# A change to a kernel

A Trainium2 kernel in Tile. Each change is traced through the code before it is run; then its result is given, and at the end why.

## The inputs

From the reference program:

~~~python
D_MODEL = 1024
BATCH = 1
SEQ = 1024
DEPTH = 2
GRID_W = 64
CTX_LEN = 256
CHUNK = 64
ROPE_THETA = 10000.0
RET_HEADS = 4
RET_DH = 64
RET_W = RET_HEADS * RET_DH
GLA_HEADS = 4
GLA_DK = 48
GLA_DV = 96
GLA_KW = GLA_HEADS * GLA_DK
GLA_VW = GLA_HEADS * GLA_DV
GLA_RANK = 16
GLA_TAU = 16.0
RWKV_HEADS = 6
RWKV_DH = 64
RWKV_W = RWKV_HEADS * RWKV_DH
RWKV_W_RANK = 64
RWKV_A_RANK = 64
RWKV_G_RANK = 128
MIX_W = RET_W + GLA_VW + RWKV_W
RET_COLS = (RET_W, RET_W, RET_W, RET_W)
GLA_COLS = (GLA_KW, GLA_KW, GLA_VW, GLA_VW, GLA_RANK, GLA_RANK)
RWKV_COLS = (RWKV_W, RWKV_W, RWKV_W, RWKV_W_RANK, RWKV_W_RANK, RWKV_A_RANK, RWKV_G_RANK)
RET_IN = 4 * RET_W
GLA_IN = 2 * GLA_KW + 2 * GLA_VW + 2 * GLA_RANK
RWKV_IN = 3 * RWKV_W + 2 * RWKV_W_RANK + RWKV_A_RANK + RWKV_G_RANK
IN_W = RET_IN + GLA_IN + RWKV_IN
FFN_HIDDEN = -(-8 * D_MODEL // (3 * 256)) * 256
kernel_name = "hybrid_retnet_gla_rwkv7_prefix_dit_block"
_first_inputs = setup_inputs
~~~

The reference program's inputs, by name, type and shape:

~~~text
x: float32 [1, 1024, 1024]
c: float32 [1, 1024]
ctx: float32 [1, 256, 1024]
c_ctx: float32 [1024]
w_mod: float32 [2, 1024, 6144]
b_mod: float32 [2, 6144]
norm_mix_pre: float32 [2, 1024]
norm_mix_post: float32 [2, 1024]
norm_ffn_pre: float32 [2, 1024]
norm_ffn_post: float32 [2, 1024]
w_in: float32 [2, 1024, 3680]
ret_norm: float32 [2, 256]
gla_wa2_f: float32 [2, 16, 192]
gla_ba_f: float32 [2, 192]
gla_wa2_b: float32 [2, 16, 192]
gla_ba_b: float32 [2, 192]
gla_norm: float32 [2, 96]
rw_conv: float32 [2, 3, 1472]
rw_w0_f: float32 [2, 384]
rw_w2_f: float32 [2, 64, 384]
rw_w0_b: float32 [2, 384]
rw_w2_b: float32 [2, 64, 384]
rw_a0: float32 [2, 384]
rw_a2: float32 [2, 64, 384]
rw_g2: float32 [2, 128, 384]
rw_k_k: float32 [2, 384]
rw_k_a: float32 [2, 384]
rw_r_k: float32 [2, 6, 64]
rw_ln_w: float32 [2, 384]
rw_ln_b: float32 [2, 384]
w_out: float32 [2, 1024, 1024]
w_ffn_gate: float32 [2, 1024, 2816]
w_ffn_up: float32 [2, 1024, 2816]
w_ffn_down: float32 [2, 2816, 1024]
~~~

## The kernel

This version passes the check below. Parts that the changes do not touch are left out, as marked.

~~~python
import numpy as np
import concourse.bass as bass
import concourse.tile as tile
from concourse import mybir
F32 = mybir.dt.float32
F32R = mybir.dt.float32r
BF16 = mybir.dt.bfloat16
I32 = mybir.dt.int32
AF = mybir.ActivationFunctionType
ALU = mybir.AluOpType
AX = mybir.AxisListType
PSUM = bass.MemoryType.PSUM
DRAM = bass.MemoryType.DRAM
D = 1024
KT = 8
CTX = 256
SEQ = 1024
TOK = CTX + SEQ
DEPTH = 2
FFN = 2816
HT = FFN // 128
IN_W = 3680
from itertools import chain
EV = 1
XB = 1
HG = 500
WR = 1
WM = 2
MB = 24
HI = 0
OF = 1
GR = 1.1
GB = 4
RB = 2
NB1 = 1
SR = 0
SK = 1
GA = 0
DT = 40
DU = 4
HT_ = 2000
TR = 10
TO = 10
TM = 0
MO = 1
XZ = 0
C2 = 1
NV = 2
PA = 7
NR = 2
AB = 5
HP = 5000,4500,4500
N1, N2 = 2,20
NS = 4
# ... lines 55 to 57 left out
PW = TOK + 1
BLK = [(0, 256), (256, 512), (768, 512)]
PCOL = [0, 257, 769]
VEC = [("norm_mix_pre", 8), ("norm_mix_post", 8), ("norm_ffn_pre", 8), ("norm_ffn_post", 8),
       ("rw_a0", 3), ("rw_k_k", 3), ("rw_k_a", 3), ("rw_r_k", 3), ("rw_ln_w", 3), ("rw_ln_b", 3),
       ("rw_w0_f", 3), ("rw_w0_b", 3), ("b_mod", 48)]
NVEC = sum(k for _, k in VEC)
def rw_where(u):
    ns = [(0, 1), (1, 0)][u // 2] if u < 4 else (u // 2, 11 - u // 2)
    return [(ns[0], u % 2), (ns[1], 1 - u % 2)]
def blk_of(i):
    if i < 2:
        return 0, 128 * i
    if i < 6:
        return 1, 128 * (i - 2)
    return 2, 128 * (i - 6)
def pcol(n):
    return 128 * n + (1 if n >= 2 else 0)
def host_constants():
# ... lines 77 to 124 left out
    c["gdiag"] = np.tile(2.0 * np.eye(64), (2, 1)).astype(f)
# ... lines 126 to 155 left out
class Kern:
    def __init__(self, nc, tc, I, out):
        self.nc, self.tc, self.I, self.out = nc, tc, I, out
        self.uid = 0
        self.table, self.tabled = None, []
        self.modT = {}
    def nm(self, s):
        self.uid += 1
        return f"{s}_{self.uid}"
    def pool(self, name, side=None, bufs=1, space=None):
        kw = dict(name=self.nm(name), bufs=bufs)
        if space is not None:
            kw["space"] = space
        else:
            kw["side"] = side
        if space != DRAM:
            kw["reuse_waits"] = "tile"
        g = self.tc.tile_pool(**kw)
        p = g.__enter__()
        return g, p
    def t(self, p, shape, tag, dt=F32, bufs=1):
        return p.tile(shape, dt, tag=tag, name=self.nm(tag), bufs=bufs)
    def pd(self):
        return self.psd.tile([128, 512], F32, tag="d", name=self.nm("pd"), bufs=self.nd)
    def pm(self):
        return self.psum.tile([128, 512], F32, tag="m", name=self.nm("pm"), bufs=self.banks[1])
    def pn(self):
        return (self.psum if self.banks[1] else self.psr).tile([128, 512], F32, tag="n", name=self.nm("pn"), bufs=self.banks[2])
    def pt(self, tag, bufs):
        return self.psum.tile([128, 512], F32, tag=tag, name=self.nm("p" + tag), bufs=bufs)
    def pr(self, tag, bufs):
        return self.psr.tile([128, 512], F32, tag=tag, name=self.nm("r" + tag), bufs=bufs)
    def open_psum(self, *banks):
        self.banks = (0, *banks)
        self.gpsum, self.psum = self.pool("psum", space=PSUM)
    def open_psd(self, nd=3):
        self.nd = nd
        self.gpsd, self.psd = self.pool("psd", space=PSUM)
        self.pd()
    TABLES = {AF.Exp: "natural_log_exp_and_others", AF.Ln: "natural_log_exp_and_others",
              AF.Tanh: "sigmoid_and_others", AF.Sigmoid: "sigmoid_and_others", AF.Silu: "silu_and_others"}
    def after(self, later, earlier):
        self.tc.add_manual_dep(
            later.ins, earlier.ins.name,
            mybir.DependencyInfo(mybir.DependencyClass.NoSync, mybir.DependencyReason.DATA), reason="table")
    def act(self, out, in_, f, bias=0.0, scale=1.0):
        tb = self.TABLES.get(f)
        if tb is not None and tb != self.table:
            ld = self.nc.scalar.preload_act_table_set(tb)
            for i in self.tabled:
                self.after(ld, i)
            self.table, self.tabled, self.load = tb, [], ld
        if isinstance(bias, str):
            bias = self.bias[bias][: out.shape[0]]
        i = self.nc.scalar.activation(out, in_, f, bias=bias, scale=scale)
        if tb is not None:
            self.after(i, self.load)
            self.tabled.append(i)
        return i
    def mm(self, out, l, r, start=True, stop=True, skip=False):
        return self.nc.tensor.matmul(out, l, r, start=start, stop=stop, skip_group_check=skip)
    def dma(self, out, in_):
        return self.nc.sync.dma_start(out=out, in_=in_)
    def setup(self):
        nc, I = self.nc, self.I
# ... lines 221 to 223 left out
        self.gG, self.G = self.pool("glob", side="left")
        G = self.G
        self.ident = self.t(G, [128, 128], "ident")
        self.dma(self.ident, I["ident"])
        self.ones = self.t(G, [128, 128], "ones")
        self.dma(self.ones, I["ones"])
        self.bones = self.t(G, [128, 128], "bones")
        self.dma(self.bones, I["bones"])
# ... lines 232 to 252 left out
    def vectors(self, l):
        vt = self.t(self.G, [128, NVEC + 36], f"vt{l}")
        self.dma(vt, self.I["vecs"][l])
        V, o = {}, 0
        for name, k in VEC:
            V[name] = vt[:, o:o + k]
            o += k
        V["taps"] = vt[:, o:o + 36].rearrange("p (k c) -> p k c", c=12)
        omka = self.t(self.G, [128, 3], f"omka{l}")
        self.nc.vector.tensor_scalar(omka, V["rw_k_a"], -1.0, 1.0, op0=ALU.mult, op1=ALU.add)
        V["omka"] = omka
        return V
    def silu_c(self):
        self.sc = self.t(self.G, [128, KT, 2], "silc")
        self.dma(self.sc, self.I["cc"])
        self.act(self.sc, self.sc, AF.Silu)
    def mod(self, l, V, p, parts, bufs):
        nc, I = self.nc, self.I
        if l not in self.modT:
            self.modT[l] = self.t(self.G, [128, 48, 2], f"modT{l}")
        mt = self.modT[l]
        for m in parts:
            ps = self.pn()
            for kt in range(KT):
                for hf in range(2):
                    w = self.t(p, [128, 512], "wmod", bufs=bufs)
                    self.dma(w, I["w_mod"][l, 128 * kt:128 * kt + 128, 1024 * m + 512 * hf:1024 * m + 512 * hf + 512])
                    for g in range(2):
                        q = 2 * hf + g
                        self.mm(ps[32 * q:32 * q + 2, 0:256], self.sc[:, kt, :], w[:, 256 * g:256 * g + 256],
                                start=(kt == 0), stop=(kt == KT - 1))
            row = self.t(p, [128, 256], "mrow", bufs=1)
            nc.vector.memset(row, 0.0)
            for g in range(4):
                nc.scalar.copy(row[32 * g:32 * g + 2, :], ps[32 * g:32 * g + 2, 0:256])
            pt = self.pn()
            for q in range(2):
                nc.tensor.transpose(pt[:, 128 * q:128 * q + 128], row[:, 128 * q:128 * q + 128], self.ident)
            bm = V["b_mod"][:, 8 * m:8 * m + 8].rearrange("p (g q) -> p g q", q=2)
            for s in range(2):
                nc.vector.tensor_tensor(
                    mt[:, 8 * m:8 * m + 8, s].rearrange("p (g q) -> p g q", q=2),
                    pt[:, 0:256].rearrange("p (q g r) -> p g q r", g=4, r=32)[:, :, :, s], bm, op=ALU.add)
    def mod_gain(self, l, V, part_scale, gname, add_one):
        nc = self.nc
        o = self.t(self.G, [128, KT, 2], f"gain{l}_{part_scale}")
        mt = self.modT[l][:, 8 * part_scale:8 * part_scale + 8, :]
        g = V[gname]
        for s in range(2):
            if add_one:
                nc.vector.scalar_tensor_tensor(o[:, :, s], mt[:, :, s], 1.0, g, op0=ALU.add, op1=ALU.mult)
            else:
                nc.vector.tensor_tensor(o[:, :, s], mt[:, :, s], g, op=ALU.mult)
        return o
    def rstd(self, x, b, dst, pe=False):
        nc = self.nc
        n = BLK[b][1]
        ps = self.pn()
        if pe:
            for kt in range(KT):
                sq = self.t(self.N, [128, 512], ("nsq", "nacc", "nacc2")[kt % 3], bufs=1)[:, :n]
                self.act(sq, x[:, kt, :], AF.Square)
                self.mm(ps[:, :n], self.ones, sq, start=kt == 0, stop=kt == KT - 1)
        else:
            acc = self.t(self.N, [128, 512], "nacc", bufs=1)[:, :n]
            acc2 = self.t(self.N, [128, 512], "nacc2", bufs=1)[:, :n]
            for kt in range(KT):
                if kt < 2:
                    self.act(acc2 if kt else acc, x[:, kt, :], AF.Square)
                    continue
                sq = self.t(self.N, [128, 512], "nsq", bufs=1)[:, :n]
                self.act(sq, x[:, kt, :], AF.Square)
                if kt % 2 == 0:
                    nc.vector.tensor_tensor(acc, acc, sq, op=ALU.add)
                else:
                    nc.gpsimd.tensor_tensor(acc2, acc2, sq, op=ALU.add)
            nc.vector.tensor_tensor(acc, acc, acc2, op=ALU.add)
            self.mm(ps[:, :n], self.ones, acc)
        self.act(dst, ps[:, :n], AF.Ln, bias="e6", scale=1.0 / D)
        self.act(dst, dst, AF.Exp, scale=-0.5)
    def split_norm(self, x, b, A, B, s, xh, xl, pe=False):
        nc = self.nc
        n = BLK[b][1]
        rs = self.t(self.N, [128, 512], "nrs", bufs=1)[:, :n]
        self.rstd(x, b, rs, pe)
        for kt in range(KT):
            v = self.t(self.N, [128, 512], "nv", bufs=NV)[:, :n]
            (nc.gpsimd if kt % 3 == 2 else nc.vector).tensor_tensor(v, x[:, kt, :], rs, op=ALU.mult)
            self.act(v, v, AF.Identity, bias=B[:, kt, s:s + 1], scale=A[:, kt, s:s + 1])
            nc.vector.tensor_copy(xh[:, kt, :], v)
            e = nc.gpsimd if kt % 2 else nc.vector
            e.tensor_tensor(xl[:, kt, :], v, xh[:, kt, :].bitcast(F32), op=ALU.subtract)
    def norm_here(self, x, b, A, B, s):
        n = BLK[b][1]
        rs = self.t(self.N, [128, 512], "nrs", bufs=1)[:, :n]
        self.rstd(x, b, rs)
        for kt in range(KT):
            (self.nc.gpsimd if kt % 3 == 2 else self.nc.vector).tensor_tensor(x[:, kt, :], x[:, kt, :], rs, op=ALU.mult)
            self.act(x[:, kt, :], x[:, kt, :], AF.Identity, bias=B[:, kt, s:s + 1], scale=A[:, kt, s:s + 1])
    def resid(self, f, b, gp, s, xsrc, xdst, pe=False, px=None):
        nc = self.nc
# ... lines 354 to 358 left out
        for kt in range(KT):
# ... lines 360 to 365 left out
    def xn_tiles(self, blocks):
        xh, xl = {}, {}
        for b in blocks:
            A = self.A2 if b == 2 else self.A01
            xh[b] = self.t(A, [128, KT, BLK[b][1]], f"xh{b}", F32R)
            xl[b] = self.t(A, [128, KT, BLK[b][1]], f"xl{b}", F32R)
        return xh, xl
    def weights(self, p, segs, width):
        nc = self.nc
        nk = 4 if width == 256 else KT
        bufs = 3 if width == 256 else 2
        wh, wl = ([self.t(p, [128, nk, width], f"{x}{width}", F32R, bufs=bufs) for _ in range(KT // nk)] for x in ("whi", "wlo"))
        kr = 4 if width == 256 else KT
        for h in range(width // 128):
            parts = [(max(o, 128 * h), min(o + s.shape[1], 128 * h + 128), o, s) for o, s in segs]
            parts = [x for x in parts if x[0] < x[1]]
            w = slice(128 * h, 128 * h + 128)
            for k0 in range(0, KT, kr):
                raw = self.t(p, [128, kr, 128], "wraw", bufs=2)
                if sum(b - a for a, b, _, _ in parts) < 128:
                    nc.gpsimd.memset(raw, 0.0)
                for a, b, o, s in parts:
                    self.dma(raw[:, :, a - 128 * h:b - 128 * h],
                             s[128 * k0:128 * (k0 + kr), a - o:b - o].rearrange("(k p) c -> p k c", p=128))
# ... lines 390 to 394 left out
    def evac(self, o, ps):
        (self.nc.vector.tensor_copy if EV else self.nc.scalar.copy)(o, ps)
    def dense_cm(self, ps, wh, wl, xh, xl, c0=0):
        for kt in range(KT):
            a, c = wh[kt][:, c0:c0 + 128], wl[kt][:, c0:c0 + 128]
            self.mm(ps, a, xh[:, kt, :], start=(kt == 0), stop=False)
            self.mm(ps, a, xl[:, kt, :], start=False, stop=False)
            self.mm(ps, c, xh[:, kt, :], start=False, stop=(kt == KT - 1))
    def dense_tm(self, ps, wh, wl, xh, xl):
        for kt in range(KT):
            self.mm(ps, xh[:, kt, :], wh[kt], start=(kt == 0), stop=False)
            self.mm(ps, xh[:, kt, :], wl[kt], start=False, stop=False)
            self.mm(ps, xl[:, kt, :], wh[kt], start=False, stop=(kt == KT - 1))
    def rwkv_in(self, l, V, W1, xh, xl, ctx_out):
        nc, I = self.nc, self.I
# ... lines 410 to 413 left out
        for tag, n, bufs in (("u", PW + 2, 2), ("keep", PW + 1, 1), ("c", PW, 4), ("tt", PW, 3), ("lgst", 512, 1), ("vt", 512, 1)):
            self.t(p, [128, n], tag, bufs=bufs)
        def run(gen, k):
            for _ in range(k):
                next(gen, None)
        w_in = I["w_in"][l]
        a2 = self.t(p, [64, 384], "a2")
# ... lines 421 to 432 left out
        NB = [(0, 512), (512, 512), (1024, 257)]
        def col(ct, wh, wl, c0, full, rows=128):
# ... lines 435 to 439 left out
            for b in range(3):
                if b == 0 and not full:
                    nc.gpsimd.memset(u[:, 1:257], 0.0)
                    continue
                n = BLK[b][1]
                ps = self.pd()
                self.dense_cm(ps[:, :n], wh, wl, xh[b], xl[b], c0)
                nc.scalar.copy(u[:rows, PCOL[b] + 1:PCOL[b] + 1 + n], ps[:rows, :n])
# ... lines 448 to 452 left out
            R = slice(0, rows)
            tp = V["taps"]
            self.act(c[R], u[R, 1:PW + 1], AF.Copy, scale=tp[R, 1, ct:ct + 1])
            nc.vector.scalar_tensor_tensor(c[R], u[R, 0:PW], tp[R, 0, ct:ct + 1], c[R], op0=ALU.mult, op1=ALU.add)
            nc.vector.scalar_tensor_tensor(c[R], u[R, 2:PW + 2], tp[R, 2, ct:ct + 1], c[R], op0=ALU.mult, op1=ALU.add)
            return c
        def seg(o, c, w):
            return (o, w_in[:, c:c + w])
        def zeros():
            if l:
                return
            zero = self.t(p, [128, PW], "a", bufs=AB)[:, 0:96]
            nc.gpsimd.memset(zero, 0.0)
            for im in self.XE:
                self.dma(im, zero.unsqueeze(1).to_broadcast([128, 24, 96]))
# ... lines 468 to 471 left out
        def wcol(i):
            if i % 2 == 0:
                segs = []
                for k in range(2):
                    c, w = cols[i + k]
                    segs.append(seg(128 * k, RW0 + c, w))
                    if w < 128:
                        segs.append(seg(128 * k + w, GLA0 + 1152, 32))
                pair[i // 2] = self.weights(W1, segs, 256)
            return (*pair[i // 2], 128 * (i % 2))
# ... lines 482 to 519 left out
        for j in range(3):
# ... lines 521 to 531 left out
            self.act(rn, rn, AF.Ln)
            self.act(rn, rn, AF.Exp, scale=-0.5)
            nc.vector.tensor_tensor(kk, kk, rn, op=ALU.mult)
            self.rw_row(l, 9 + j, kk)
# ... lines 536 to 542 left out
        for j in range(3):
            run(inv, 3)
            rc = col(3 + j, *wcol(6 + 2 * j), ctx_out)
            self.rw_row(l, j, rc)
            run(inv, 4)
# ... lines 548 to 573 left out
        run(inv, 100)
        g.__exit__(None, None, None)
    def rw_heads(self, t, e):
        return t.rearrange("p (j e) x -> p e j x", e=2)[:, e]
    def rw_masked(self, o, ps, m):
        self.nc.vector.tensor_tensor(o, ps, m.unsqueeze(1).to_broadcast([m.shape[0], 3, 64]), op=ALU.mult)
    def rw_P(self, p):
        P = self.t(p, [128, 2, 3, 66], "P")
        self.nc.gpsimd.memset(P[:, 0, :, 0:1], 1.0)
        self.nc.gpsimd.memset(P[:, 1, :, 65:66], 1.0)
        return P
    def rw_row(self, l, i, t, back=False):
        for c0, c1, o in ((0, 4, 0), (4, 20, pcol(2))):
            m = self.OPS[l][:, c0:c1, i, :]
            x = t[:, o:o + 64 * (c1 - c0)].rearrange("p (c x) -> p c x", x=64)
            self.dma(*((x, m) if back else (m, x)))
    def rw_load(self, l, P, X, u):
# ... lines 591 to 594 left out
        for d, (n, c) in enumerate(rw_where(u)):
# ... lines 596 to 602 left out
            cu, kk, kka = (X[:, d, o - lo:o - lo + 3] for o in ((12, 6, 9) if d else (6, 9, 12)))
            self.act(P[:, d, :, 1:65], cu, AF.Exp, scale=-half)
            self.act(cu, cu, AF.Exp, scale=half)
            r.append((cu, kk, kka))
        return r
    def rw_decayed(self, dst, ops, P):
        for d in range(2):
            self.nc.vector.tensor_tensor(dst[:, d, :, 0:64], ops[d][1], P[:, d, :, 2 * d:2 * d + 64], op=ALU.mult)
    def rw_inverses(self, l, p):
        nc = self.nc
        P = self.rw_P(p)
        for u in range(20):
            bi, w = u // 4, slice(6 * (u % 4), 6 * (u % 4) + 6)
            X = self.t(p, [128, PW], "a", bufs=AB)[:, 0:1152].rearrange("p (d i x) -> p d i x", d=2, x=64)
            ops = self.rw_load(l, P, X, u)
            T = self.t(p, [128, PW], "a", bufs=AB)
            M = T[:, 0:768].rearrange("p (d j x) -> p d j x", d=2, j=3)
            A = T[:, 768:1152].rearrange("p (h x) -> p h x", h=6)
# ... lines 621 to 623 left out
            for e in range(2):
                R = slice(64 * e, 64 * e + 64)
                ps = self.pn()
                for j in range(3):
                    for d in range(2):
# ... lines 629 to 632 left out
            if u % 4 == 3:
                self.rw_inverse(l, bi)
            yield
    def rw_inverse(self, l, bi):
        nc, p = self.nc, self.inv
        L = self.t(p, [96, 1024], "L")
# ... lines 639 to 651 left out
        LT = self.t(p, [96, 1024], "LT")
        LT3 = LT.rearrange("q (s t) -> q s t", t=32)
        eng.tensor_copy(LT3, L.rearrange("q (s t) -> q t s", t=32))
        for g, src, col in ((0, L3, 0), (1, L3, 32), (2, LT3, 0), (3, LT3, 32), (0, LT3, 64), (3, L3, 64)):
            self.dma(self.XE[bi][32 * g:32 * g + 32, :, col:col + 32].rearrange("s q t -> q s t"), src[24 * g:24 * g + 24])
    def silu(self, p, o, x):
        nc = self.nc
        e = self.t(p, [128, 512 if x.shape[1] > 256 else 256], "silu", bufs=1)[:, :x.shape[1]]
        nc.vector.tensor_scalar(e, x, -80.0, None, op0=ALU.max)
        self.act(e, e, AF.Exp, scale=-1.0)
        self.act(e, e, AF.Ln, bias="one")
        self.act(e, e, AF.Exp, scale=-1.0)
        nc.vector.tensor_tensor(o, x, e, op=ALU.mult)
    def gla_in(self, l, W1, xh, xl, ctx_out):
        nc, I = self.nc, self.I
        w_in = I["w_in"][l]
        def qk(t0):
            c = GLA0 + (0 if t0 < 2 else 192)
            wh, wl = self.weights(W1, [(64 * h, w_in[:, c + 48 * h:c + 48 * h + 48]) for h in range(4)], 256)
            for t in (t0, t0 + 1):
                for b in range(3):
                    if b == 0 and t < 2 and not ctx_out:
                        continue
                    n0, n = BLK[b]
                    ps = self.pd()
                    self.dense_cm(ps[:, :n], wh, wl, xh[b], xl[b], 128 * (t % 2))
                    for o in range(0, n, 256):
                        st = self.t(self.st, [128, 256], "st", bufs=6)
                        if t < 2:
                            self.act(st, ps[:, o:o + 256], AF.Copy, scale=48.0 ** -0.5)
                        else:
                            nc.scalar.copy(st, ps[:, o:o + 256])
                        self.dma(self.QK[l][:, t, n0 + o:n0 + o + 256], st)
                    yield n / 100
        def vg(m):
            wh, wl = self.weights(W1, [(0, w_in[:, GLA0 + 384 + 256 * m:GLA0 + 640 + 256 * m])], 256)
            for i in range(10):
                b, o = blk_of(i)
                if i < 2 and m == 2 and not ctx_out:
                    continue
                ps = self.pd()
                self.dense_tm(ps[:, :256], wh, wl, xh[b][:, :, o:o + 128], xl[b][:, :, o:o + 128])
                st = self.t(self.st, [128, 256], "st", bufs=6)
                v = 256 if m == 0 else (128 if m == 1 else 0)
                self.evac(st, ps[:, :256])
                if v < 256:
                    self.silu(self.st, st[:, v:], st[:, v:])
                self.dma(self.VG[l][128 * i:128 * i + 128, 256 * m:256 * m + 256], st)
                yield 2.56
        yield from qk(2)
        yield from vg(0)
        yield from vg(1)
        yield 0
        yield from qk(0)
        yield from vg(2)
    def ret_in(self, l, W1, xh, xl, ctx_out):
        nc, I = self.nc, self.I
        w_in = I["w_in"][l]
        for m in (1, 2, 0, 3):
            wh, wl = self.weights(W1, [(0, w_in[:, 256 * m:256 * m + 256])], 256)
            for i in range(10):
                b, o = blk_of(i)
                if i < 2 and m in (0, 3) and not ctx_out:
                    continue
                ps = self.pd()
                self.dense_tm(ps[:, :256], wh, wl, xh[b][:, :, o:o + 128], xl[b][:, :, o:o + 128])
                st = self.t(self.st, [128, 256], "st", bufs=6)
                self.evac(st, ps[:, :256])
                if m == 3:
                    self.silu(self.st, st, st)
                self.dma(self.UR[l][128 * i:128 * i + 128, 256 * m:256 * m + 256], st)
                yield 2.56
    def ret(self, l, ctx_out, p):
        nc, I = self.nc, self.I
        dec = self.t(p, [128, 4, 128], "rdec")
        self.dma(dec, I["rdec"])
        kd = self.t(p, [128, 2, 4], "rkd")
        self.dma(kd, I["rkd"])
        qd = self.t(p, [128, 2, 2, 128], "rqd")
        self.dma(qd, I["rqd"])
        cd = self.t(p, [128, 2, 2], "rcd")
        self.dma(cd, I["rcd"])
        rope = self.t(p, [128, 8, 2, 2, 16], "rope")
        self.dma(rope, I["rope"])
        rn = self.t(p, [128, 256], "rnorm")
        self.dma(rn, I["ret_norm"][l].partition_broadcast(128))
        Sf = [self.t(p, [128, 128], f"Sf{i}") for i in range(2)]
        QZ = [self.t(p, [128, 2, 2, 128], f"rqz{i}") for i in range(2)]
        for qz in QZ:
            nc.gpsimd.memset(qz, 0.0)
        def rot(dst, src, n):
# ... lines 743 to 755 left out
        def khat(d, n, k):
            kh = self.t(p, [128, 256], "khat", bufs=2)
            (nc.gpsimd if OF & 8 else nc.vector).tensor_tensor(kh.rearrange("p (h x) -> p h x", h=4), k.rearrange("p (h x) -> p h x", h=4),
                                    kd[:, d, :].unsqueeze(2).to_broadcast([128, 4, 64]), op=ALU.mult)
            return kh
        def upd(d, new, old, kh, v):
            ps = self.pr("r", RB)
            for h in range(4):
                e, t = h % 2, h // 2
                self.mm(ps[64 * e:64 * e + 64, 64 * t:64 * t + 64], kh[:, 64 * h:64 * h + 64], v[:, 64 * h:64 * h + 64])
            if old is None:
                nc.vector.tensor_copy(new, ps[:, 0:128])
                return
            for t in range(2):
                nc.vector.scalar_tensor_tensor(new[:, 64 * t:64 * t + 64], old[:, 64 * t:64 * t + 64],
                                               cd[:, d, t:t + 1], ps[:, 64 * t:64 * t + 64], op0=ALU.mult, op1=ALU.add)
        order = [1, 0] + list(range(9, 1, -1))
        prev = None
        for n in order:
# ... lines 775 to 784 left out
            if nx < 10:
# ... lines 786 to 788 left out
                prev = new
            yield 2
        S = [None]
        B = {}
        def front(n):
# ... lines 794 to 797 left out
            kh = khat(0, n, k) if n < 9 else None
            if not (ctx_out or n >= 2):
                B[n] = v, kh
                return
# ... lines 802 to 824 left out
        def back(n):
            v, kh = B[n][:2]
            out = len(B[n]) > 2
            if out:
                gt, kT, qz, qx = B[n][2:]
                psc = self.pr("r", RB)
                for t in range(2):
                    self.mm(psc[:, 256 * t:256 * t + 256], kT[:, t, :], qz[:, t].rearrange("p e i -> p (e i)"))
                sc = self.t(p, [128, 4, 128], "sc", bufs=2)
                nc.vector.tensor_tensor(sc, psc.rearrange("p (a b) -> p a b", b=128), dec, op=ALU.mult)
                po = self.pr("r", RB)
                hasf, hasb = S[0] is not None, n != 1
                if hasb:
                    sb = self.t(p, [128, 128], "Sl", bufs=2)
                    self.dma(sb, self.SR[l][n])
                for h in range(4):
                    e, t = h % 2, h // 2
                    o = po[:, 64 * h:64 * h + 64]
                    self.mm(o, sc[:, h, :], v[:, 64 * h:64 * h + 64], stop=not (hasf or hasb))
                    if hasf:
                        self.mm(o, qx[:, 0, t, e, :], S[0][:, 64 * t:64 * t + 64],
                                start=False, stop=not hasb)
                    if hasb:
                        self.mm(o, qx[:, 1, t, e, :], sb[:, 64 * t:64 * t + 64],
                                start=False, stop=True)
            if n < 9:
                new = Sf[n % 2]
                upd(0, new, S[0], kh, v)
                S[0] = new
            if not out:
                return
            mu = self.t(p, [128, 4], "mu", bufs=2)
# ... lines 857 to 865 left out
            nc.vector.tensor_reduce(va, sq.rearrange("p (h x) -> p h x", h=4), axis=AX.X, op=ALU.add)
            self.act(va, va, AF.Ln, bias="e5", scale=1.0 / 64)
            self.act(va, va, AF.Exp, scale=-0.5)
            nc.vector.tensor_tensor(y3, y3, va.unsqueeze(2).to_broadcast([128, 4, 64]), op=ALU.mult)
            nc.gpsimd.tensor_tensor(gt, gt, rn, op=ALU.mult)
# ... lines 871 to 885 left out
    def gla_consts(self, l, p, d0):
        nc, I = self.nc, self.I
        uout = self.t(p, [128, 130], "guout")
        self.dma(uout, I["guout"][:, d0])
        wa2 = self.t(p, [49, 256], "wa2")
        self.dma(wa2, I["gwa"][l])
        return dict(uout=uout, wa2=wa2)
    def gla_logsig(self, p, ps):
        nc = self.nc
        n = ps.shape[1]
        z = self.t(p, [128, n], "gz", bufs=2)
        e = self.t(p, [128, n], "ge", bufs=1)
        self.act(e, ps, AF.Abs)
        self.act(e, e, AF.Exp, scale=-1.0)
        self.act(e, e, AF.Ln, bias="one")
        nc.vector.scalar_tensor_tensor(z, ps, 0.0, e, op0=ALU.min, op1=ALU.subtract)
        return z
    def gla_lr(self, l, p, n, nb=2):
        lr = self.t(p, [49, 128], "glr", bufs=nb)
        self.nc.gpsimd.memset(lr, 1.0)
        for d in range(2):
            self.dma(lr[32 * d:32 * d + 16, :], self.LRG[l][16 * d:16 * d + 16, 128 * n:128 * n + 128])
        return lr
    def gla_upd(self, new, old, dcol, khT, v, r, ps):
        nc = self.nc
        for h in range(4):
            e, t = h % 2, h // 2
            self.mm(ps[64 * e:64 * e + 64, 96 * t:96 * t + 96], khT[64 * r:64 * r + 64, 64 * h:64 * h + 64],
                    v[64 * r:64 * r + 64, 96 * h:96 * h + 96])
        if old is None:
            nc.scalar.copy(new, ps[:, 0:192])
            return
        for t in range(2):
            nc.vector.scalar_tensor_tensor(new[:, 96 * t:96 * t + 96], old[:, 96 * t:96 * t + 96], dcol[:, t, 0:1],
                                           ps[:, 96 * t:96 * t + 96], op0=ALU.mult, op1=ALU.add)
    def gla_khT(self, p, kh, pt, nb=2):
        for t in range(2):
            self.nc.tensor.transpose(pt[:, 128 * t:128 * t + 128], kh[:, t, :], self.ident)
        o = self.t(p, [128, 256], "gkhT", bufs=nb)
        self.nc.scalar.copy(o, pt[:, 0:256])
        return o
    def gla_state(self, l, p, C, d, n, bank, nb=2):
# ... lines 928 to 933 left out
        ps = bank()
        self.mm(ps[:, 0:256], lr[32 * d:32 * d + 17, :], C["wa2"][32 * d:32 * d + 17, :])
        la = self.gla_logsig(p, ps[:, 0:256])
        ps = bank()
        for t in range(2):
            self.mm(ps[:, 130 * t:130 * t + 130], la[:, 128 * t:128 * t + 128], C["uout"])
        E = self.t(p, [128, 2, 130], "gE", bufs=1)
# ... lines 941 to 943 left out
    def gla_back(self, l, p):
        C = self.gla_consts(l, p, 1)
        def bank():
            return self.pd()
        order = [3, 2, 1, 0] + list(range(19, 3, -1))
        prev = None
        for n in [1, 0] + list(range(9, 1, -1)):
            with self.tc.high_priority(offset=HG):
                khT, E, v = self.gla_state(l, p, C, 1, n, bank, 1)
                for r in (1, 0):
                    c = 2 * n + r
                    nx = order.index(c) + 1
                    if nx < 20:
                        new = self.t(p, [128, 192], "gSb", bufs=2)
                        self.gla_upd(new, prev, E[:, :, 128 + r:129 + r], khT, v, r, bank())
                        prev = new
                        self.dma(self.SB[l][order[nx]], new)
            yield 2
    def gla(self, l, ctx_out, p):
        nc, I = self.nc, self.I
# ... lines 964 to 971 left out
        C = self.gla_consts(l, p, 0)
        wa2 = C["wa2"]
        Sf = [self.t(p, [128, 192], f"gSf{i}") for i in range(2)]
        QZ = [self.t(p, [128, 2, 2, 128], f"gqz{i}") for i in range(2)]
        for qz in QZ:
            nc.gpsimd.memset(qz, 0.0)
        def early():
            return self.pt("g1", GB)
        def late():
            return self.pt("g2", 1)
        S = [None, 0]
        B = {}
        def update(dcol, khT, v, r, bank):
            new = Sf[S[1]]
            self.gla_upd(new, S[0], dcol, khT, v, r, bank)
            S[0] = new
            S[1] ^= 1
# ... lines 989 to 1008 left out
        def scores(n):
# ... lines 1010 to 1014 left out
            for t in range(2):
                EX, QT = {}, {}
# ... lines 1017 to 1116 left out
    def rwkv(self, l, V, ctx_out):
# ... lines 1118 to 1120 left out
        SD = [self.t(p, [128, 2, 3, 128], f"SD{i}") for i in range(2)]
        for x in SD:
            nc.gpsimd.memset(x, 0.0)
        P = self.rw_P(p)
        S = [None]
        NB = 2
        D = range(2)
        heads, masked, where = self.rw_heads, self.rw_masked, rw_where
        def pre(u):
            out = ctx_out or u >= 4
            lo = 0 if out else 3
            X = self.t(p, [128, 2, 15, 64], "X", bufs=XB)[:, :, lo:15]
            ops = self.rw_load(l, P, X, u)
            AR = self.t(p, [128, 2, 3, 128], "AR", bufs=NB)
            BK = self.t(p, [128, 2, 3, 128], "BK", bufs=2)
            PC = self.t(p, [128, 2, 3], "PC", bufs=NB)
# ... lines 1137 to 1143 left out
            SAV = self.t(p, [128, 2, 384], "SAV", bufs=NB)
            for d, (n, c) in enumerate(where(u)):
                self.dma(SAV[64 - 64 * d:128 - 64 * d, d, :], self.VT[l][128 * n + 64 * c:128 * n + 64 * c + 64])
            XE = self.t(p, [128, 6, 128], "XE", bufs=NB)
# ... lines 1148 to 1150 left out
            W = self.t(p, [128, 6, 32], "Wc")
# ... lines 1152 to 1163 left out
            SA = self.t(p, [128, 6, 64], "SA", bufs=NB)
            SR = self.t(p, [128, 2, 6, 64], "SR", bufs=NB) if out else None
            n = 128 if out else 64
            for e in range(2):
                R = slice(64 * e, 64 * e + 64)
# ... lines 1169 to 1191 left out
            BKT = self.t(p, [128, 2, 384], "BKT", bufs=NB)
# ... lines 1193 to 1198 left out
        def step(u, B):
            old = S[0]
            AR, SA, SR, BKT, SAV, PC, XE = (B[x] for x in ("AR", "SA", "SR", "BKT", "SAV", "PC", "XE"))
            T = [slice(64 * d, 64 * d + 64) for d in D]
            O = [slice(64 - 64 * d, 128 - 64 * d) for d in D]
# ... lines 1204 to 1256 left out
        def hp(k):
            return self.tc.high_priority(offset=HP[k])
# ... lines 1259 to 1261 left out
        for u in range(20):
# ... lines 1263 to 1267 left out
            yield
    def rwkv_out(self, l, V, ctx_out, p):
        nc = self.nc
        for n in ([0, 1] if ctx_out else []) + [5, 6, 4, 7, 3, 8, 2, 9]:
            c0 = pcol(n)
            gb = self.t(p, [128, 2, 3, 128], "fgb")
            self.dma(gb, self.GB[l].rearrange("p (a j) t -> p a j t", a=2)[:, :, :, c0:c0 + 128])
            ox = self.t(p, [128, 2, 384], "Ox")
            for d in range(2):
                self.dma(ox[:, d], self.OT[l][d, n])
            o = self.t(p, [128, 384], "fo", bufs=2)
            ov = o.rearrange("p (h x) -> p h x", h=6)
            nc.gpsimd.tensor_tensor(o, ox[:, 0], ox[:, 1], op=ALU.add)
            mu = self.t(p, [128, 6], "fmu", bufs=2)
            nc.vector.tensor_reduce(mu, ov, axis=AX.X, op=ALU.add)
            nc.vector.tensor_scalar(mu, mu, 1.0 / 64, None, op0=ALU.mult)
            nc.vector.tensor_tensor(ov, ov, mu.unsqueeze(2).to_broadcast([128, 6, 64]), op=ALU.subtract)
            sq = self.t(p, [128, 384], "fsq")
            self.act(sq, o, AF.Square)
            va = self.t(p, [128, 6], "fva", bufs=2)
            nc.vector.tensor_reduce(va, sq.rearrange("p (h x) -> p h x", h=6), axis=AX.X, op=ALU.add)
            self.act(va, va, AF.Ln, bias="e645", scale=1.0 / 64)
            self.act(va, va, AF.Exp, scale=-0.5)
            nc.vector.tensor_tensor(ov, ov, va.unsqueeze(2).to_broadcast([128, 6, 64]), op=ALU.mult)
            ps = self.pn()
            for j in range(3):
                nc.tensor.transpose(ps[:, 128 * j:128 * j + 128], o[:, 128 * j:128 * j + 128], self.ident)
            y = self.t(p, [128, 3, 128], "fy", bufs=2)
            for j in range(3):
                if OF & 32:
                    self.act(y[:, j], ps[:, 128 * j:128 * j + 128], AF.Copy, scale=V["rw_ln_w"][:, j:j + 1])
                    continue
                nc.vector.scalar_tensor_tensor(y[:, j], ps[:, 128 * j:128 * j + 128], V["rw_ln_w"][:, j:j + 1], gb[:, 1, j],
                                               op0=ALU.mult, op1=ALU.add)
            if OF & 32:
                nc.gpsimd.tensor_tensor(y, y, gb[:, 1], op=ALU.add)
            nc.gpsimd.tensor_tensor(y, y, gb[:, 0], op=ALU.mult)
            self.dma(self.YT[l][:, 5:8, 128 * n:128 * n + 128], y)
            yield
    def y_load(self, l, b, f, p):
        nc = self.nc
        t0, n = BLK[b]
        yh, yl = (self.t(p, [128, KT, n], f"y{x}{b}", F32R) for x in "hl")
        for k0, k1 in ((0, 2), (5, 8), (2, 5)):
            self.dma(f[:, k0:k1, :], self.YT[l][:, k0:k1, t0:t0 + n])
            for kt in range(k0, k1):
                nc.scalar.copy(yh[:, kt, :], f[:, kt, :])
                (nc.gpsimd if kt % 2 else nc.vector).tensor_tensor(
                    yl[:, kt, :], f[:, kt, :], yh[:, kt, :].bitcast(F32), op=ALU.subtract)
        return yh, yl
    def raw(self, p, src):
        r = self.t(p, [128, 2048], "raw", bufs=2)
        self.dma(r, src)
        return r
    def slot(self, p, src, e):
        hi = self.t(p, [128, 512], "shi", F32R, bufs=NS)
        lo = self.t(p, [128, 512], "slo", F32R, bufs=NS)
        self.nc.scalar.copy(hi, src)
        e.tensor_tensor(lo, src, hi.bitcast(F32), op=ALU.subtract)
        return hi, lo
    def mm3(self, ps, w, c0, xh, xl, start, stop, skip=False):
        a, c = w[0][:, c0:c0 + 128], w[1][:, c0:c0 + 128]
        self.mm(ps, a, xh, start, False, skip)
        self.mm(ps, a, xl, False, False, skip)
        self.mm(ps, c, xh, False, stop, skip)
    def w_out(self, l, p, bs, f, bank, py):
        y = {b: self.y_load(l, b, f[b], py) for b in bs}
        for m2 in range(KT // 2):
            raw = self.raw(p, self.I["wo"][l, m2])
            for m in range(2):
                w = [self.slot(p, raw[:, 1024 * m + 512 * k:1024 * m + 512 * k + 512], self.nc.gpsimd) for k in range(2)]
                for b in bs:
                    ps = bank()[:, :BLK[b][1]]
                    for kt in range(KT):
                        self.mm3(ps, w[kt // 4], 128 * (kt % 4), y[b][0][:, kt, :], y[b][1][:, kt, :], kt == 0, kt == KT - 1)
                    self.nc.scalar.copy(f[b][:, 2 * m2 + m, :], ps)
            yield
    def f_tiles(self, p, bs):
        return {b: self.t(p, [128, KT, BLK[b][1]], f"f{b}") for b in bs}
    PRODUCTS = ("11", "S2", "S3", "S1", "12", "22", "S4")
# ... lines 1348 to 1351 left out
        def split(name, kt, src, e):
            h, lo = xc[name]
            nc.scalar.copy(h[:, kt, :], src)
            e.tensor_tensor(lo[:, kt, :], src, h[:, kt, :].bitcast(F32), op=ALU.subtract)
        for kt in range(4):
            split("11", kt, T[0][:, kt, :], g if kt % 2 else v)
        for kt in range(4):
# ... lines 1359 to 1366 left out
    def operands_late(self, xc, T):
        for i, name in enumerate(("22", "S4")):
            h, lo = xc[name]
            for kt in range(4):
                x = T[1][:, kt + 4 - 4 * i, :]
                self.nc.scalar.copy(h[:, kt, :], x)
                self.nc.vector.tensor_tensor(lo[:, kt, :], x, h[:, kt, :].bitcast(F32), op=ALU.subtract)
    def xc_tiles(self, p, names, n, i):
        return {x: tuple(self.t(p, [128, 4, n], f"{x}{k}{i}", F32R) for k in "hl") for x in names}
    def quad(self, W, S, raw, xcs, out):
# ... lines 1377 to 1379 left out
        B = raw.rearrange("p (k c x) -> p k c x", k=2, c=2)
        o = out.rearrange("p c (g t x) -> p c t g x", g=ng, t=2)
        def diff(a, b):
            t = self.t(W, [128, 512], "tw", bufs=3)
            v.tensor_tensor(t, a, b, op=ALU.subtract)
            return t
        def prod(bank, name, src, e, first=True):
            w = self.slot(W, src, e)
            for i, xc in enumerate(xcs):
                h, lo = xc[name]
                for kt in range(4):
                    self.mm3(bank[:, i * n:i * n + n], w, 128 * kt, h[:, kt, :], lo[:, kt, :],
                             first and i == 0 and kt == 0, i == ng - 1 and kt == 3, not first)
        def u(tag):
            return self.t(S, [128, ng * n], tag, bufs=2)
        def r(x):
            return x.rearrange("p (g x) -> p g x", g=ng)
        pa, pb, pc, pd = (self.pd()[:, :ng * n] for _ in range(4))
# ... lines 1398 to 1418 left out
    def gate(self, S, g, n):
        nc = self.nc
        e = self.t(S, [128, 2, n], "e")
        nc.vector.tensor_scalar(e, g, -80.0, None, op0=ALU.max)
        self.act(e, e, AF.Exp, scale=-1.0)
        self.act(e, e, AF.Ln, bias="one")
        self.act(e, e, AF.Exp, scale=-1.0)
        nc.vector.tensor_tensor(g, g, e, op=ALU.mult)
    def hidden(self, l, W, S, j, xcs, t0):
        n = len(xcs) * 2 * xcs[0]["11"][0].shape[2]
        o = []
        for i in range(2):
            raw = self.raw(W, self.I["wgu"][l, j, i])
            x = self.t(S, [128, 2, n], "gu"[i])
            self.quad(W, S, raw, xcs, x)
            if i == 0:
                self.gate(S, x, n)
            o.append(x)
        self.nc.vector.tensor_tensor(o[1], o[1], o[0], op=ALU.mult)
        self.dma(self.H[l][:, 2 * j:2 * j + 2, t0:t0 + n], o[1])
# ... lines 1439 to 1459 left out
    def ffn(self, l, f, gp1, A2, B2, gp2, A1n, B1n):
        nc, I = self.nc, self.I
# ... lines 1462 to 1468 left out
        def res(b, px):
            self.resid(f[b], b, gp1, 1 if b == 0 else 0, xsrc, self.XD[1], px=px)
        def norm(b):
            self.norm_here(f[b], b, A2, B2, 1 if b == 0 else 0)
        def over(*gs):
            for g in gs:
                g.__exit__(None, None, None)
        if not last:
            gXO, XO = self.pool("XO", side=self.a)
            next(wo)
            res(0, XO)
            norm(0)
# ... lines 1481 to 1484 left out
            for _ in wo:
                pass
            over(gY)
            T = [f[1], f[2]]
# ... lines 1489 to 1509 left out
        else:
            gX, X = {}, {}
            xc = []
            for b in (1, 2):
                gXO, XO = self.pool("XO", side=self.a)
                if b == 1:
                    next(wo)
                res(b, XO)
                over(gXO)
# ... lines 1519 to 1521 left out
                T = [f[b][:, :, 256 * k:256 * k + 256] for k in range(2)]
                self.operands(xc[-1], X[b], T)
                self.operands_late(xc[-1], T)
                if b == 1:
                    for _ in wo:
                        pass
                    over(gY, self.gF01)
                    gS, S = self.pool("S", side=self.o)
# ... lines 1530 to 1545 left out
        for bs in [(1,), (2,) if last else (0, 2)]:
# ... lines 1547 to 1572 left out
            for b in bs:
                s = 1 if b == 0 else 0
                self.resid(facc[b], b, gp2, s, self.XD[1], self.out if last else self.XD[0], b != 1)
                if not last:
                    h, lo = self.xn_tiles([b])
                    nh.update(h)
# ... lines 1579 to 1588 left out
    def layer_vecs(self, l):
        V = self.V[l]
        A1 = self.mod_gain(l, V, 1, "norm_mix_pre", True)
        B1 = self.modT[l][:, 0:8, :]
        return A1, B1
    def run(self):
# ... lines 1595 to 1609 left out
        for b in range(3):
            self.split_norm(f[b], b, A1, B1, 1 if b == 0 else 0, xh[b], xl[b], True)
        g0.__exit__(None, None, None)
        gF.__exit__(None, None, None)
        self.gN.__exit__(None, None, None)
        for l in range(DEPTH):
            V = self.V[l]
            ctx_out = l < DEPTH - 1
            self.a, self.o = ("left", "right") if l % 2 else ("right", "left")
            gW1, W1 = self.pool("W1", side=self.a)
            self.rwkv_in(l, V, W1, xh, xl, ctx_out)
            self.gpsum.__exit__(None, None, None)
            gpsr, self.psr = self.pool("psr", space=PSUM)
            gst, self.st = self.pool("st", side=self.a)
            rw = self.rwkv(l, V, ctx_out)
            next(rw)
            ggb, gbk = self.pool("gbk", side=self.a)
            def run(gen, budget=1e9):
                while budget > 0:
                    c = next(gen, None)
                    if c is None or (c == 0 and budget < 1e8):
                        return
                    budget -= c
            gi = self.gla_in(l, W1, xh, xl, ctx_out)
            ri = self.ret_in(l, W1, xh, xl, ctx_out)
            gb = self.gla_back(l, gbk)
            for k in range(20):
                next(rw)
                if k < N1:
                    run(gi, 77 / N1)
                if k == N1 - 1:
                    for c in gi:
                        if GA and c == 0:
                            break
                if N1 <= k < N2:
                    run(chain(gi, ri), DT / (N2 - N1))
                    run(gb, GR)
            for _ in rw:
                pass
            self.grw.__exit__(None, None, None)
            gpsr.__exit__(None, None, None)
            self.banks = (0, 0, 1)
            gpsr, self.psr = self.pool("psr", space=PSUM)
            gf, pf = self.pool("rwout", side=self.o)
            gX, X = self.pool("X", side=self.o)
            rt = self.ret(l, ctx_out, X)
            ro = self.rwkv_out(l, V, ctx_out, pf)
            todo = [(l, m) for m in (2, 3, 4, 5)] + ([(1, 0), (1, 1)] if ctx_out else [])
            def mods(k):
                while k and todo:
                    ll, m = todo.pop(0)
                    self.mod(ll, self.V[ll], pmod, [m], 4)
                    k -= 1
            run(gb)
            for k in range(10):
                run(chain(gi, ri), DU)
                with self.tc.high_priority(offset=HT_):
                    if k < TR:
                        next(rt)
                    if k < TO:
                        next(ro, None)
            for _ in chain(gi, ri):
                pass
            ggb.__exit__(None, None, None)
            gst.__exit__(None, None, None)
            self.ginv.__exit__(None, None, None)
            gW1.__exit__(None, None, None)
            self.gA2.__exit__(None, None, None)
            self.gA01.__exit__(None, None, None)
            gpsr.__exit__(None, None, None)
            self.gpsd.__exit__(None, None, None)
            self.open_psum(0, 1)
            gpsr, self.psr = self.pool("psr", space=PSUM)
            gm, pmod = self.pool("pmod", side=self.o)
            gl, pg = self.pool("gla", side=self.a)
            gla = self.gla(l, ctx_out, pg)
            for k in range(PA):
                next(gla)
                for _ in range(NR):
                    next(rt, None)
                next(ro, None)
                mods(1)
            for g in (rt, ro):
                for _ in g:
                    pass
            mods(9)
            gpsr.__exit__(None, None, None)
            gpsr, self.psr = self.pool("psr", space=PSUM)
            gm.__exit__(None, None, None)
            gX.__exit__(None, None, None)
            gf.__exit__(None, None, None)
            self.gN, self.N = self.pool("N", side=self.o)
            if not ctx_out:
                self.gF2, self.F2 = self.pool("F2", side=self.o)
                f2 = self.f_tiles(self.F2, [2])
            self.gF01, self.F01 = self.pool("F01", side=self.o)
            gY, Y = self.pool("Y", side=self.o)
            gWo, Wo = self.pool("Wo", side=self.o)
            bs = (1, 0) if ctx_out else (1,)
            f = self.f_tiles(self.F01, bs)
            gp1 = self.mod_gain(l, V, 2, "norm_mix_post", False)
            A2 = self.mod_gain(l, V, 4, "norm_ffn_pre", True)
            B2 = self.modT[l][:, 24:32, :]
            wo = self.w_out(l, Wo, bs, f, lambda: self.pr('w', 2), Y)
            for _ in range(10 - PA):
                next(gla)
                for _ in range(WR):
                    next(wo, None)
            for _ in wo:
                pass
            gWo.__exit__(None, None, None)
            gY.__exit__(None, None, None)
            if ctx_out:
                self.gF2, self.F2 = self.pool("F2", side=self.o)
                f2 = self.f_tiles(self.F2, [2])
            f.update(f2)
            gl.__exit__(None, None, None)
            gpsr.__exit__(None, None, None)
            self.gpsum.__exit__(None, None, None)
            self.open_psd(4)
            self.open_psum(3, 1)
            gp2 = self.mod_gain(l, V, 5, "norm_ffn_post", False)
            A1n, B1n = self.layer_vecs(l + 1) if ctx_out else (None, None)
            xh, xl = self.ffn(l, f, gp1, A2, B2, gp2, A1n, B1n)
        self.gG.__exit__(None, None, None)
        self.gdram.__exit__(None, None, None)
        self.gpsum.__exit__(None, None, None)
        self.gpsd.__exit__(None, None, None)
_INS = ["w_mod", "w_in", "ret_norm", "gla_norm", "rw_w2_f", "rw_w2_b",
        "rw_a2", "rw_g2"]
# ... lines 1740 to 1769 left out
def kernel(**inputs):
# ... lines 1771 to 1773 left out
    arrays, I = {}, {}
    named = lay_out(inputs)
    named.update(host_constants())
    for name, a in named.items():
        arrays[f"in_{name}"] = a
        I[name] = nc.dram_tensor(f"in_{name}", a.shape, mybir.dt.from_np(a.dtype), kind="ExternalInput").ap()
    out = nc.dram_tensor("out_x", (128, KT, SEQ), F32, kind="ExternalOutput").ap()
# ... lines 1781 to 1785 left out
~~~

## The check

Each version is built for the chip and then run in the instruction-level simulator with its race detector on. The run must end, and the outputs must be finite and agree with the reference within bounds. A version can fail by a data race, a semaphore race, a deadlock, NaN or inf, wrong values, a read of memory that it has not written, or a refusal by the build. The simulator fills memory that was never written with NaN and refuses most reads of bytes that still belong to an earlier tile. Tile gives a tile its slot at its first write; tiles of one tag take their slots in the order in which the code first writes them, while other ready work may be reordered; a deadlock over slots is found when the kernel is built.

## Change 1, to the kernel above

~~~diff
--- before.py
+++ after.py
@@ -293,6 +293,32 @@
                 nc.vector.tensor_tensor(
                     mt[:, 8 * m:8 * m + 8, s].rearrange("p (g q) -> p g q", q=2),
                     pt[:, 0:256].rearrange("p (q g r) -> p g q r", g=4, r=32)[:, :, :, s], bm, op=ALU.add)
+    def mod_wide(self, l, V, p, parts):
+        nc, I = self.nc, self.I
+        if l not in self.modT:
+            self.modT[l] = self.t(self.G, [128, 48, 2], f"modT{l}")
+        mt = self.modT[l]
+        for m in parts:
+            for hf in range(2):
+                acc = self.t(p, [128, 2, 512], "macc")
+                for kt in range(KT):
+                    w = self.t(p, [128, 512], "wmod", bufs=2)
+                    c = 1024 * m + 512 * hf
+                    self.dma(w, I["w_mod"][l, 128 * kt:128 * kt + 128, c:c + 512])
+                    for s in range(2):
+                        x = self.sc[:, kt, s:s + 1]
+                        if kt == 0:
+                            nc.gpsimd.tensor_scalar(acc[:, s], w, x, None, op0=ALU.mult)
+                        else:
+                            nc.gpsimd.scalar_tensor_tensor(acc[:, s], w, x, acc[:, s], op0=ALU.mult, op1=ALU.add)
+                    yield
+                ps = self.pn()
+                for s in range(2):
+                    for j in range(4):
+                        self.mm(ps[:, 4 * s + j:4 * s + j + 1], acc[:, s, 128 * j:128 * j + 128], self.ones[:, 0:1])
+                o = 8 * m + 4 * hf
+                for s in range(2):
+                    nc.vector.tensor_tensor(mt[:, o:o + 4, s], ps[:, 4 * s:4 * s + 4], V["b_mod"][:, o:o + 4], op=ALU.add)
     def mod_gain(self, l, V, part_scale, gname, add_one):
         nc = self.nc
         o = self.t(self.G, [128, KT, 2], f"gain{l}_{part_scale}")
@@ -1633,6 +1659,8 @@
             gi = self.gla_in(l, W1, xh, xl, ctx_out)
             ri = self.ret_in(l, W1, xh, xl, ctx_out)
             gb = self.gla_back(l, gbk)
+            gmw, pmw = self.pool("pmw", side=self.a)
+            mw = self.mod_wide(l, V, pmw, (2, 3, 4, 5))
             for k in range(20):
                 next(rw)
                 if k < N1:
@@ -1644,8 +1672,12 @@
                 if N1 <= k < N2:
                     run(chain(gi, ri), DT / (N2 - N1))
                     run(gb, GR)
-            for _ in rw:
-                pass
+                for _ in range(4):
+                    next(mw, None)
+            for g in (rw, mw):
+                for _ in g:
+                    pass
+            gmw.__exit__(None, None, None)
             self.grw.__exit__(None, None, None)
             gpsr.__exit__(None, None, None)
             self.banks = (0, 0, 1)
@@ -1654,7 +1686,7 @@
             gX, X = self.pool("X", side=self.o)
             rt = self.ret(l, ctx_out, X)
             ro = self.rwkv_out(l, V, ctx_out, pf)
-            todo = [(l, m) for m in (2, 3, 4, 5)] + ([(1, 0), (1, 1)] if ctx_out else [])
+            todo = [(1, 0), (1, 1)] if ctx_out else []
             def mods(k):
                 while k and todo:
                     ll, m = todo.pop(0)
~~~

### Trace

1. The hunks in order.
   - Hunk 1 adds `mod_wide`, a generator. SBUF tags: `macc` [128, 2, 512] F32 with one buffer, and `wmod` [128, 512] with two. One PSUM tile comes from `self.pn()` per half, and the results go to `mt`.
   - Hunk 2 opens pool `pmw` on side `self.a` after `gbk`, and makes `mw` for parts 2 to 5 of layer `l`.
   - Hunk 3 calls `next(mw, None)` four times per `k`, drains `rw` and `mw`, and closes `pmw` before `grw` and `gpsr`.
   - Hunk 4 removes (l, 2..5) from `todo`, leaving (1, 0) and (1, 1) in layer 0 and nothing in layer 1.

2. Trip counts. There are 4 parts, 2 halves and 8 `kt`, so 64 yields. At four per `k`, the 64th yield is reached at k = 15. The code after it (the last half's matmuls and bias adds) runs at the first `next` of k = 16. Later calls return None, and the drain finds nothing. In layer 1, `while k and todo` stops at once on an empty list. No count is left over.

3. Do the indices agree with the old `mod`? In the old code channel 1024m + 256g + 128q + c lands in column 8m + 2g + q. In the new code the channel is 1024m + 512hf + 128j + c and the column is 8m + 4hf + j.
   - First: m = 2, hf = 0, j = 0 is column 16 in both.
   - Middle: m = 3, hf = 1, j = 2 is column 30; the old g = 3, q = 0 gives 24 + 6 = 30.
   - Last: m = 5, hf = 1, j = 3 is column 47, the end of 48.

   `b_mod` is sliced with the same o, so the mapping holds.

4. Does the arithmetic give the product? `acc[:, s]` gathers the sum over kt of w[p] * sc[p, kt, s], starting from a plain multiply at kt == 0, so nothing unwritten is read. The matmul with `acc[:, s, 128 * j:128 * j + 128]` as stationary operand and `self.ones[:, 0:1]` as moving operand sums over p, giving 128 output partitions and one column. The values agree, up to fp32 order.

5. Eight matmuls, each with the default start=True, write columns 0 to 7 of one bank. Could one clear another? The Trainium skill's PSUM page says that the starting matmul clears bits over the bank and not data, and that only a later accumulating matmul suffers. Each column here is one complete group, so the sums survive.

6. Operands. GpSimd touches `acc`, `w` and `self.sc`, all SBUF F32, and x is a [128, 1] operand written in `silu_c`. PSUM is read only by `nc.vector.tensor_tensor`, with one PSUM input. Whether the builder takes `scalar_tensor_tensor` on GpSimd is not stated by the Trainium skill and is not shown by a printed line, so no fault is charged there. In-place `acc[:, s]` uses identical patterns, and Tile orders successive uses.

7. Slots. `wmod` has two buffers in `pmw`. The third load waits for the two GpSimd uses of the first, and those depend only on earlier loads. `macc` of the next half waits for the eight matmuls of the last, which depend only on the accumulator, the ones and the PSUM tile. No circular wait shows within `mod_wide`, provided the PSUM tile can be had.

8. Space. `pmw` adds 4096 bytes of `macc` and 2 * 2048 of `wmod`, 8192 bytes per partition. On side `self.a`, `pmw` opens after `W1`, `st` and `gbk` and closes first, so nesting holds. The full total cannot be formed, since the tiles of `rwkv` and of the setup are partly left out.

9. Which pool serves `self.pn()` here? Its line is `(self.psum if self.banks[1] else self.psr).tile(... bufs=self.banks[2])`. Take layer 1. At the end of layer 0, `self.open_psum(3, 2)` sets `self.banks = (0, 3, 2)` and opens `self.psum`. Then, in layer 1, `rwkv_in` runs, followed by `self.gpsum.__exit__(None, None, None)`, which closes that pool. The next line opens `psr` but does not change `self.banks`. So banks[1] is 3 and `pn()` picks `self.psum`, which is already closed.

10. Does layer 0 differ? Its opening call is in left-out lines. But `split_norm` calls `rstd`, which calls `pn()`, and `rw_inverses` also calls `pn()`, both before the first printed assignment of `self.psr`. That points to a nonzero banks[1] in layer 0 too. Three left-out lines at the head of `rwkv` run before `mw` starts and could set `self.banks`. No printed line does so.

11. Is there another setting before `mw` runs? The printed `self.banks = (0, 0, 1)` stands after `self.grw.__exit__` and the closing of the first `psr`. It precedes the second `psr`, whose `n` tile `rwkv_out` needs. `mw` is fully drained before that line. The printed users of PSUM in this phase, `gla_in`, `ret_in` and `gla_back`, all take `self.pd()`. `mod_wide` is thus the first printed caller of `pn()` between the closing of `self.psum` and the resetting of `self.banks`.

12. Consequence. At the end of the first half, at k = 2 (the ninth `next`), a tile is requested from a pool that has been exited, and whose banks may have been handed to `psr`. The request happens while the kernel is being traced, before any simulation. A build that checks pool life stops there. If it did not, the bank could coincide with one of `psr`, bringing a slot cycle or a foreign-tile access. If left-out lines did make `pn()` use `psr`, the new tag `n` would add a bank beside `psd` and the tags of `rwkv`. The sum of eight banks cannot be formed.

13. Removed work. Parts 2 to 5 of `modT[l]` are now written before `mod_gain` for parts 2, 4 and 5 and the `B2` slice read them. `mods` still supplies (1, 0) and (1, 1) for `layer_vecs`. No read loses its writer.

14. Weighing. The arithmetic, indices, counts and SBUF nesting close. The open fault is `ps = self.pn()` resolving to the exited `self.psum`, on every schedule and, on the printed lines, certain in layer 1. What the builder does with such a request is not printed. A refusal during the build is the likeliest forecast, with a slot deadlock or a read of another tile's bytes behind it.

Verdict before the run: the build refuses it (chance of passing: 9 in 100).

### Result

The version was refused by the build.

~~~text
ValueError: I-4003: Engine Pool is invalid for TensorScalarPtr instruction. Must be DVE. A scalar_tensor_tensor runs only on the Vector engine (DVE), and the compiler refuses the program. Use nc.vector.scalar_tensor_tensor
  line 1814, in kernel: Kern(nc, tc, I, out).run()
  line 1676, in run: next(mw, None)
  line 313, in mod_wide: nc.gpsimd.scalar_tensor_tensor(acc[:, s], w, x, acc[:, s], op0=ALU.mult, op1=ALU.add)
~~~

## Trying a fix

The message refuses `nc.gpsimd.scalar_tensor_tensor`: engine Pool is invalid for `TensorScalarPtr`, which must be DVE. Line 313 in `mod_wide`, called by `next(mw, None)` at line 1676, brings it about. At kt == 0 the plain `nc.gpsimd.tensor_scalar` was taken; the accumulation branch at kt == 1 set off the refusal. The fused accumulation needs an engine that has the instruction. `nc.vector` has it and needs no scratch tile, while a multiply and an add on GpSimd would need one. Steps 9 to 12 found a second fault not yet reached: in layer 1 `self.pn()` picks the exited `self.psum`, since `self.banks` is (0, 3, 2). `self.pd()` supplies an open pool, the one `gla_in` and `gla_back` use in this loop.

~~~diff
--- before.py
+++ after.py
@@ -311,7 +311,7 @@
                             nc.gpsimd.tensor_scalar(acc[:, s], w, x, None, op0=ALU.mult)
                         else:
-                            nc.gpsimd.scalar_tensor_tensor(acc[:, s], w, x, acc[:, s], op0=ALU.mult, op1=ALU.add)
+                            nc.vector.scalar_tensor_tensor(acc[:, s], w, x, acc[:, s], op0=ALU.mult, op1=ALU.add)
                     yield
-                ps = self.pn()
+                ps = self.pd()
                 for s in range(2):
                     for j in range(4):
~~~

The fused accumulation now runs on the engine named by the message, and Tile orders it after the GpSimd multiply. The tile from `self.pd()` is in a pool that stays open past `mw`, and its eight sums are released by two Vector adds, so no slot cycle shows. The main risk is space: `pmw` adds 8192 bytes per partition beside `rwkv`, `W1`, `st` and `gbk`, whose total rests partly on left-out lines and is likely near the limit. Chance of passing: 57 in 100.

The patched version passed the check.

The pass confirms the `nc.vector` line; the patched version was not run on a chip. The patch cures the fault for the check. It gives up GpSimd for kt = 1 to 7, leaving it the kt == 0 multiplies. No run tested the `self.pd()` swap alone, so "a second fault not yet reached" is not proven: left-out lines in `rwkv` could set `self.banks`, and the try guessed that they do not.

## Why change 1 failed

A scalar_tensor_tensor runs on the Vector engine alone. That rule comes from the build's message; no printed line states it. Before the change the printed code kept to it: each printed scalar_tensor_tensor goes to `nc.vector`, and the printed arithmetic on `nc.gpsimd` is `tensor_tensor`.

On a chip. The build refuses this version, so no program exists and nothing reaches a chip.

The trace in hindsight. The forecast of a refusal was right, but by a wrong cause: step 14 blamed `ps = self.pn()`, while the build stopped at the GpSimd instruction.

Step 6 decided it. It named the instruction and then wrote "no fault is charged there"; the message settles that doubt.

Step 14's "The open fault" is false: the fault met first comes at the second `next`, while `pn()` waits for the ninth, at k = 2.

Steps 9 to 12 rested partly on left-out lines, and on a guess about requests from a closed pool. No run reached `pn()` in `mod_wide`; the patched version has `self.pd()` there, so its pass does not settle that doubt. Step 8 left the space total open; the patched version kept all 8192 bytes of `pmw` and passed. The counts in steps 2, 3 and 8 hold.

To carry over. When a change moves arithmetic to GpSimd, check each instruction kind against what that engine accepts: here `scalar_tensor_tensor` was refused on Pool, while `tensor_tensor` on `nc.gpsimd` stands in the kernel that passed.
